# A change to a kernel

A Trainium2 kernel in Tile. Each change is traced through the code before it is run; then its result is given, and at the end why.

## The inputs

From the reference program:

~~~python
D_MODEL = 1024
BATCH = 1
SEQ = 1024
DEPTH = 1
CHUNK = 64
EPS = 1e-6
GLA_HEADS = 4
GLA_DK = 128
GLA_DV = 128
GLA_LOWRANK = 16
GLA_TAU = 16.0
GLA_QK = GLA_HEADS * GLA_DK
GLA_V = GLA_HEADS * GLA_DV
SGU_GROUPS = 4
SGU_GROUP_DIM = 128
SGU_BLOCK = 128
SGU_W = SGU_GROUPS * SGU_GROUP_DIM
PEER_HEADS = 8
PEER_DKEY = 256
PEER_NKEYS = 128
PEER_TOPK = 16
PEER_EXPERTS = PEER_NKEYS * PEER_NKEYS
PEER_TOKEN_BLOCK = 128
IN_COLS = (GLA_QK, GLA_QK, GLA_V, GLA_V, GLA_LOWRANK, SGU_W, SGU_W, D_MODEL, D_MODEL)
IN_WIDTH = sum(IN_COLS)
kernel_name = "hybrid_gla_sgu_peer_block"
_drawn_inputs = setup_inputs
def setup_inputs(seed: int = 0) -> dict:
    key = jax.random.key(seed)
    ks = jax.random.split(key, 24)
    f32 = jnp.float32
    L, D = DEPTH, D_MODEL
    nrm = lambda k, shape, scale: jax.random.normal(k, shape, f32) * scale
    return {
        "x": jax.random.normal(ks[0], (BATCH, SEQ, D), f32),
        "norm1_g": 1.0 + nrm(ks[1], (L, D), 0.02),
        "w_in": nrm(ks[2], (L, D, IN_WIDTH), D ** -0.5),
        "w_gate_up": nrm(ks[3], (L, GLA_LOWRANK, GLA_QK), GLA_LOWRANK ** -0.5),
        "b_gate": 1.0 + nrm(ks[4], (L, GLA_QK), 0.1),
        "gla_norm_g": 1.0 + nrm(ks[5], (L, GLA_V), 0.02),
        "sgu_ln_g": 1.0 + nrm(ks[6], (L, SGU_W), 0.02),
        "sgu_ln_b": nrm(ks[7], (L, SGU_W), 0.02),
        "sgu_w": nrm(ks[8], (L, SGU_GROUPS, SGU_BLOCK, SGU_BLOCK), 0.5 * SGU_BLOCK ** -0.5),
        "sgu_b": 1.0 + nrm(ks[9], (L, SGU_GROUPS, SGU_BLOCK), 0.02),
        "w_branch_a": nrm(ks[10], (L, GLA_V, D), GLA_V ** -0.5),
        "w_branch_b": nrm(ks[11], (L, SGU_W, D), SGU_W ** -0.5),
        "w_out": nrm(ks[12], (L, D, D), D ** -0.5),
        "norm2_g": 1.0 + nrm(ks[13], (L, D), 0.02),
        "peer_wq": nrm(ks[14], (L, D, PEER_HEADS * PEER_DKEY), D ** -0.5),
        "peer_k1": nrm(ks[15], (L, PEER_NKEYS, PEER_DKEY // 2), (PEER_DKEY // 2) ** -0.5),
        "peer_k2": nrm(ks[16], (L, PEER_NKEYS, PEER_DKEY // 2), (PEER_DKEY // 2) ** -0.5),
        "peer_u": nrm(ks[17], (L, PEER_EXPERTS, D), D ** -0.5),
        "peer_v": nrm(ks[18], (L, PEER_EXPERTS, D), PEER_HEADS ** -0.5),
        "final_g": 1.0 + nrm(ks[19], (D,), 0.02),
    }
def setup_inputs(seed=0):
    import zlib
    import numpy as np
    out = dict(_drawn_inputs(seed))
    spreads = {}
    factors = {'gla_norm_g': 64.664,
     'sgu_ln_g': 140.776,
     'sgu_ln_b': 138.804,
     'sgu_b': 65.345,
     'final_g': 22.737,
     'norm2_g': 20.09}
    for name, (base, spread) in spreads.items():
        noise = np.random.default_rng([zlib.crc32(name.encode()), seed]).standard_normal(out[name].shape)
        drawn = base * np.exp(spread * noise) if base else spread * noise
        out[name] = __import__('jax').numpy.asarray(drawn.astype(out[name].dtype))
    for name, factor in factors.items():
        out[name] = (out[name] * factor).astype(out[name].dtype)
    return out
~~~

## The kernel

This version passes the check below. Parts that the changes do not touch are left out, as marked.

~~~python
from contextlib import ExitStack
import concourse.bass as bass
import concourse.tile as tile
from concourse.ap import dram_disjoint_views
from concourse import mybir
from concourse.masks import make_identity
from concourse._compat import with_exitstack
F32 = mybir.dt.float32
F32R = mybir.dt.float32r
BF16 = mybir.dt.bfloat16
I32 = mybir.dt.int32
U32 = mybir.dt.uint32
# ... lines 13 to 17 left out
PSUM = bass.MemoryType.PSUM
DRAM = bass.MemoryType.DRAM
P = 128
T = 1024
D = 1024
DC = D // P
NBLK = T // P
EPS = 1e-6
HEADS = 8
TOPK = 16
HK = HEADS * TOPK
NEG = -3.0e38
GROUPS = ("ddd", "ddg", "gg")
HEAD = 24
GI = 3
# ... lines 33 to 38 left out
NCAND = sum(na * nb for _, na, nb in RECTS)
CH_SV, CH_K, CH_V, CH_R, CH_SU, CH_Q, CH_GA, CH_GB = 0, 4, 8, 12, 16, 20, 24, 32
@with_exitstack
def block_kernel(ctx: ExitStack, tc: tile.TileContext, a, out):
    nc = tc.nc
    kinds = "".join(GROUPS)
    DB = [b for b in range(NBLK) if kinds[b] == "d"]
    GB = [b for b in range(NBLK) if kinds[b] == "g"]
    NB = len(DB)
    TB = NB * P
    const = ctx.enter_context(tc.tile_pool(name="const", bufs=1))
    keep = ctx.enter_context(tc.tile_pool(name="keep", bufs=1))
# ... lines 51 to 59 stand in the diff
    eps_t = const.tile([P, 1], F32, name="eps_t")
    nc.vector.memset(eps_t, EPS)
    iota_f = const.tile([P, P], F32, name="iota_f")
    nc.gpsimd.iota(iota_f, pattern=[[1, P]], base=0, channel_multiplier=0,
                   allow_small_or_imprecise_dtypes=True)
    h_d = [dram.tile([P, D], F32, name=f"h_d{b}") for b in range(NBLK)]
    n2_d = [dram.tile([P, D], F32, name=f"n2_d{b}") for b in range(NBLK)]
    s_d = [dram.tile([P, 2 * HEADS, P], F32, name=f"s_d{b}") for b in range(NBLK)]
    idx_f, gate = {}, {}
    for b in range(NBLK):
        idx_f[b] = (fr if b in DB else keep).tile([P, HK], F32, name=f"idx_f{b}")
        gate[b] = keep.tile([P, HK], F32, name=f"gate{b}")
    g_d = {b: dram.tile([P * P, P], F32, name=f"g_d{b}") for b in DB}
# ... lines 73 to 79 stand in the diff
    S = {"state": state0}
    def mm_ps(name):
# ... lines 82 to 88 stand in the diff
        nc.vector.tensor_scalar(v, ss, scale, EPS, op0=ALU.mult, op1=ALU.add)
        s = pool.tile([P, n], F32, name=name + "s", tag=name + "s", bufs=2)
        nc.scalar.activation(s, v, AF.Sqrt)
        r = pool.tile([P, n], F32, name=name + "r", tag=name + "r", bufs=2)
        nc.vector.reciprocal(r, s)
        q = pool.tile([P, n], F32, name=name + "q", tag=name + "q", bufs=2)
        nc.vector.tensor_tensor(q, r, r, op=ALU.mult)
        nc.vector.tensor_tensor(q, q, v, op=ALU.mult)
        nc.vector.tensor_scalar(q, q, -0.5, 1.5, op0=ALU.mult, op1=ALU.add)
        nc.vector.tensor_tensor(r, r, q, op=ALU.mult)
        return r
    def rms_rows(pool, x, g, o, name):
        ss = pool.tile([P, 1], F32, name=name + "ss", tag=name + "ss", bufs=2)
        nc.scalar.activation(o, x, AF.Square, accum_out=ss)
        r = rstd_of(pool, ss, 1.0 / D, 1, name)
        nc.vector.scalar_tensor_tensor(o, x, r, g, op0=ALU.mult, op1=ALU.mult)
    def transpose_split(src, hi, lo, nch):
        for c0 in range(0, nch, 4):
            ps = sm_ps("tp")
            for c in range(4):
                nc.tensor.transpose(ps[:, c * P:(c + 1) * P], src[:, (c0 + c) * P:(c0 + c + 1) * P], ident)
# ... lines 110 to 122 stand in the diff
    nc.gpsimd.iota(dif, pattern=[[-1, P]], base=0, channel_multiplier=1,
                   allow_small_or_imprecise_dtypes=True)
    nc.vector.tensor_scalar(mask, dif, 0.0, None, op0=ALU.is_gt)
    nc.vector.memset(mask[64:128, 0:64], 0.0)
    ind = fr.tile([P, 2], F32, name="ind")
# ... lines 128 to 374 stand in the diff
        nc.vector.max_index(ix[:, 0:8], v[:, 0:8], s)
        s2 = tk.tile([P, P], F32, name="s2")
        nc.vector.match_replace(out=s2[:, :n], in_to_replace=v[:, 0:8], in_values=s, imm_value=NEG)
        nc.vector.max(v[:, 8:16], s2[:, :n])
        nc.vector.max_index(ix[:, 8:16], v[:, 8:16], s2[:, :n])
    def topk_steps(b):
        vals = tk.tile([P, HK], F32, name="vals")
        for h in range(HEADS):
            s = tk.tile([P, 2, P], F32, name="s")
            nc.sync.dma_start(s, s_d[b][:, 2 * h:2 * h + 2, :])
            v = tk.tile([P, 2, TOPK], F32, name="v")
            ix = tk.tile([P, 2, TOPK], U32, name="ix")
            for half in range(2):
                top16(v[:, half, :], ix[:, half, :], s[:, half, :])
            x = tk.tile([P, 2, TOPK], F32, name="xf")
            nc.vector.tensor_scalar(x[:, 0, :], ix[:, 0, :], 128.0, None, op0=ALU.mult)
# ... lines 391 to 407 left out
            for k in range(TOPK):
                junk = tk.tile([P, NCAND], F32, name="junk")
                nc.vector.scalar_tensor_tensor(
                    junk, iota_f[:, :NCAND], pf[:, k:k + 1], ci, op0=ALU.is_equal,
                    op1=ALU.mult, accum_out=idx_f[b][:, h * TOPK + k:h * TOPK + k + 1])
            yield 2.5
        g = gate[b].rearrange("p (h k) -> p h k", h=HEADS)
        vb = vals.rearrange("p (h k) -> p h k", h=HEADS)
        nc.vector.tensor_tensor(g, vb, vb[:, :, 0:1].to_broadcast([P, HEADS, TOPK]), op=ALU.subtract)
        nc.scalar.activation(gate[b], gate[b], AF.Exp)
        sm = tk.tile([P, HEADS], F32, name="sm")
        nc.vector.tensor_reduce(sm, g, axis=AX.X, op=ALU.add)
        rc = tk.tile([P, HEADS], F32, name="rc")
        nc.vector.reciprocal(rc, sm)
        nc.vector.tensor_tensor(g, g, rc.unsqueeze(2).to_broadcast([P, HEADS, TOPK]), op=ALU.mult)
        yield 1.0
    def zero_fill():
        for b in DB:
# ... lines 426 to 433 stand in the diff
        before = []
        for h in range(HEADS):
            adds = []
            for k in range(TOPK):
                c = h * TOPK + k
                add = nc.gpsimd.indirect_dma_start(out=g_v[b][k].rearrange("e (t o) -> (e t) o", o=1),
                                                   out_offset=bass.IndirectOffsetOnAxis(ap=sx[:, c:c + 1], axis=0),
                                                   in_=gate[b][:, c:c + 1], in_offset=None, compute_op=ALU.add).ins
                if k == 0:
                    for x in before:
                        tc.add_manual_dep(add, x.name, SYNC, reason="adds of the head before")
                else:
                    tc.add_manual_dep(add, adds[0].name, NOSYNC, reason="behind the first add of the head")
                adds.append(add)
            before = adds
            yield 16.8
    def finish(pool, b, acc, fg):
        o = pool.tile([P, D], F32, name="fo", tag="fo", bufs=2)
        rms_rows(pool, acc, fg, o, "rf")
        nc.sync.dma_start(out[b * P:(b + 1) * P, :], o)
    last = {}
    def paced(ins):
        if "act" in last:
            tc.add_manual_dep(ins.ins, last["act"].name, SYNC, reason="pace")
    def queued(ins, engine):
        if engine in last:
            tc.add_manual_dep(ins.ins, last[engine].name, NOSYNC, reason="pace")
    def gather_steps(gat):
# ... lines 462 to 465 left out
        def u_steps(b):
            ii = gat.tile([P, HK], I32, name="ii", bufs=2)
            nc.vector.tensor_copy(ii, idx_f[b])
            n2 = gat.tile([P, D], F32, name="gn2")
# ... lines 470 to 472 left out
            def dot():
                u, k = us.pop(0)
                queued(nc.vector.scalar_tensor_tensor(u, u, 1.0, n2, op0=ALU.mult, op1=ALU.mult,
                                                      accum_out=hv[:, k:k + 1]), "dve")
            for k in range(HK):
                u = gat.tile([P, D], F32, name="gu", bufs=3)
                paced(nc.gpsimd.indirect_dma_start(out=u, out_offset=None, in_=a["pu"],
                                                   in_offset=bass.IndirectOffsetOnAxis(ap=ii[:, k:k + 1], axis=0)))
                us.append((u, k))
# ... lines 482 to 486 left out
            w = gat.tile([P, HK], F32, name="w")
            nc.scalar.activation(w, hv, AF.Gelu_apprx_tanh)
            nc.vector.tensor_tensor(w, w, gate[b], op=ALU.mult)
            tp = sm_ps("wtp")
            nc.tensor.transpose(tp[:, 0:P], idx_f[b], ident)
            nc.tensor.transpose(tp[:, P:2 * P], w, ident)
            iT = gat.tile([P, P], I32, name="iT", bufs=2)
            nc.scalar.activation(iT, tp[:, 0:P], AF.Copy)
            wT = gat.tile([P, 32, 4], F32, name="wT", bufs=2)
            nc.scalar.activation(wT.rearrange("p t g -> p g t"), tp[:, P:2 * P].rearrange("p (g t) -> p g t", g=4),
                                 AF.Copy)
            ws[b] = (iT, wT)
# ... lines 499 to 505 stand in the diff
                for dh in range(2):
                    for g in range(4):
                        queued(nc.tensor.matmul(acc[32 * g:32 * g + 32, dh, :], z[:, g, 31 - r:63 - r],
                                                vs[g][:, dh * 512:(dh + 1) * 512], start=r == 0, stop=r == 31,
                                                tile_position=(0, 32 * g)), "pe")
            prev = None
            for r in range(32):
                vs = []
                for g in range(4):
                    v = gat.tile([P, D], F32, name="gv", bufs=GVB)
# ... lines 516 to 518 left out
                    vs.append(v)
                    yield 1.46
                if prev is not None:
# ... lines 522 to 525 left out
            res = gat.tile([P, D], F32, name="gres", tag="gu", bufs=3)
            nc.sync.dma_start(res, h_d[b])
            nc.vector.tensor_tensor(res, res, acc.rearrange("p a d -> p (a d)"), op=ALU.add)
# ... lines 529 to 534 left out
        for b in GB:
            its = [v_steps(b)] + ([tu_steps(b + 1)] if b + 1 in GB else [])
# ... lines 537 to 557 left out
    def pump(us):
        for q in queues:
            q.run(us)
    def drain():
        while any(q.its for q in queues):
            pump(10.0)
    def dense(pump, q_scat):
        TP = TB // 2 if TB > 512 else TB
        NP = TB // TP
        with tc.tile_pool(name="dn", bufs=1) as dn:
            nh = dn.tile([P, DC, TB], F32R, name="dnh")
            nl = dn.tile([P, DC, TB], F32R, name="dnl")
            acc = [dn.tile([P, D], F32, name=f"dacc{b}") for b in range(NB)]
            for bb in range(NB):
                n2 = dn.tile([P, D], F32, name="dn2", tag="raw", bufs=3)
                nc.sync.dma_start(n2, n2_d[DB[bb]])
                bl = slice(bb * P, (bb + 1) * P)
                transpose_split(n2, nh[:, :, bl], nl[:, :, bl], DC)
                nc.sync.dma_start(acc[bb], h_d[DB[bb]])
            def split(dst, src):
                raw = dn.tile([P, D], F32, name="raw", tag="raw", bufs=3)
                nc.sync.dma_start(raw, src)
                hi = dn.tile([P, D], F32R, name=dst + "h", tag=dst + "h", bufs=2 if dst == "u" else GI)
                lo = dn.tile([P, D], F32R, name=dst + "l", tag=dst + "l", bufs=2 if dst == "u" else GI)
# ... lines 582 to 600 left out
            def gated(i, A):
                G = dn.tile([P, NB, P], F32, name="G", bufs=2)
# ... lines 603 to 610 left out
            def v_phase(group):
                for b in range(NB):
                    bl = slice(b * P, (b + 1) * P)
# ... lines 614 to 626 left out
            while q_scat.its:
                q_scat.run(10.0)
            prev, cur = None, []
            for i in range(P):
# ... lines 631 to 636 left out
                if not cur and prev is not None:
                    v_phase(prev)
                vh, vl = split("v", a["pv"][i * P:(i + 1) * P, :])
                cur.append((ah, al, vh, vl))
# ... lines 641 to 643 left out
            for b in range(NB):
                nc.sync.dma_start(h_d[DB[b]], acc[b])
    def topk_then_scatter(bs):
        for b in bs:
# ... lines 648 to 665 stand in the diff
        drain()
    with tc.tile_pool(name="fin", bufs=2) as fin:
        fg = bcast_row(fin, a["gf"], D, "fg")
        for b in DB + GB:
            x = fin.tile([P, D], F32, name="fx")
            nc.sync.dma_start(x, h_d[b])
            finish(fin, b, x, fg)
def layouts(i):
# ... lines 674 to 676 left out
    def chunks(w):
        n = w.shape[1] // P
        return c(w.reshape(DC, P, n, P).transpose(2, 1, 0, 3))
    r = {k: np.asarray(v) for k, v in i.items()}
    w = r["w_in"][0]
    q, k, v, rr, al, su, sv, ga, gb = np.split(w, np.cumsum([512, 512, 512, 512, 16, 512, 512, 1024])[:8], axis=1)
    wt = chunks(np.concatenate([sv, k, v, rr, su, q, ga, gb], axis=1))
    wab = np.concatenate([r["w_branch_a"][0], r["w_branch_b"][0]], axis=0)
# ... lines 685 to 719 left out
~~~

## The check

Each version is built for the chip and then run in the instruction-level simulator with its race detector on. The run must end, and the outputs must be finite and agree with the reference within bounds. A version can fail by a data race, a semaphore race, a deadlock, NaN or inf, wrong values, a read of memory that it has not written, or a refusal by the build. The simulator fills memory that was never written with NaN and refuses most reads of bytes that still belong to an earlier tile. Tile gives a tile its slot at its first write; tiles of one tag take their slots in the order in which the code first writes them, while other ready work may be reordered; a deadlock over slots is found when the kernel is built. The race detector takes semaphore waits and drains, with what follows from them, as order. Queue order serves between TensorE's matmuls and transposes, except in the row-tile case below; on another engine it does not order a compute instruction's write after an earlier compute instruction's read, whatever the distance. It also counts as data races, when nothing orders them, two engines on one PSUM bank and 32-partition quadrant, reads included; two matmuls from different row tiles of one tiling mode into one bank and quadrant; and two Pool instructions in which different Q7 cores both read or both write the same 16 partitions, the cores being counted from each operand's start partition. A wait on an engine's compute instruction covers its earlier compute instructions. Most reads of SBUF or PSUM bytes last written under another tensor's name are refused, padding included.

## Change 1, to the kernel above

~~~diff
--- before.py
+++ after.py
@@ -51,9 +51,8 @@
     tk = ctx.enter_context(tc.tile_pool(name="tk", bufs=1))
     dram = ctx.enter_context(tc.tile_pool(name="dram", bufs=1, space=DRAM))
     pmm = ctx.enter_context(tc.tile_pool(name="pmm", bufs=4, space=PSUM))
-    psm = ctx.enter_context(tc.tile_pool(name="psm", bufs=2, space=PSUM))
-    pgv = ctx.enter_context(tc.tile_pool(name="pgv", bufs=1, space=PSUM))
     fx0 = ctx.enter_context(ExitStack())
+    pools = {"sm": fx0.enter_context(tc.tile_pool(name="psm", bufs=4, space=PSUM))}
     fr = fx0.enter_context(tc.tile_pool(name="fr", bufs=1))
     ident = const.tile([P, P], F32, name="ident")
     make_identity(nc, ident)
@@ -73,7 +72,8 @@
     g_v = {b: dram_disjoint_views(g_d[b], TOPK) for b in DB}
     col = const.tile([P, 1], F32, name="col")
     nc.gpsimd.iota(col, pattern=[[0, 1]], base=0, channel_multiplier=1, allow_small_or_imprecise_dtypes=True)
-    zero = fr.tile([P, D], F32, name="zero")
+    ZW = 256
+    zero = fr.tile([P, ZW], F32, name="zero")
     nc.vector.memset(zero, 0.0)
     state0 = fr.tile([P, 4, P], F32, name="state", tag="state", bufs=2)
     nc.vector.memset(state0, 0.0)
@@ -82,7 +82,7 @@
         t = pmm.tile([P, 512], F32, name=name, tag="mm")
         return t
     def sm_ps(name):
-        t = psm.tile([P, 512], F32, name=name, tag="sm")
+        t = pools["sm"].tile([P, 512], F32, name=name, tag="sm")
         return t
     def rstd_of(pool, ss, scale, n, name):
         v = pool.tile([P, n], F32, name=name + "v", tag=name + "v", bufs=2)
@@ -110,13 +110,10 @@
             pv = ps.rearrange("p (c t) -> p c t", c=4)
             nc.scalar.activation(hi[:, c0:c0 + 4, :], pv, AF.Copy)
             nc.vector.tensor_tensor(lo[:, c0:c0 + 4, :], pv, hi[:, c0:c0 + 4, :].bitcast(F32), op=ALU.subtract)
-    def bcast_row(pool, src, n, name, tag=None):
-        t = pool.tile([P, n], F32, name=name, tag=tag or name)
-        nc.sync.dma_start(t, src.to_broadcast([P, n]))
-        return t
     kT = const.tile([P, 2, P], F32, name="kT")
     nc.sync.dma_start(kT, a["kT"])
-    wga = fr.tile([17, 512], F32, name="wga")
+    wgb = fr.tile([33, 512], F32, name="wgb")
+    wga = wgb[0:17, :]
     nc.sync.dma_start(wga, a["w_ga"])
     mask = fr.tile([P, P], F32, name="mask")
     dif = fr.tile([P, P], F32, name="dif")
@@ -128,247 +125,290 @@
     nc.vector.memset(ind, 0.0)
     nc.vector.memset(ind[0:64, 0:1], 1.0)
     nc.vector.memset(ind[64:128, 1:2], 1.0)
-    def front(g0, nb, pump):
-        TG = nb * P
-        with ExitStack() as fx:
-            fp = fx.enter_context(tc.tile_pool(name=f"fp{g0}", bufs=1))
-            wp = fx.enter_context(tc.tile_pool(name=f"wp{g0}", bufs=2))
-            wk = fx.enter_context(tc.tile_pool(name=f"wk{g0}", bufs=2))
-            def load_w(src, c0, n):
-                hi = wp.tile([P, DC, n * P], F32R, name="whi", tag="whi")
-                lo = wp.tile([P, DC, n * P], F32R, name="wlo", tag="wlo")
-                for j in range(n):
-                    raw = wp.tile([P, DC, P], F32, name="wraw", tag="wraw", bufs=2)
-                    nc.sync.dma_start(raw, src[c0 + j])
+    def bcast_row(pool, src, n, name, tag=None):
+        t = pool.tile([P, n], F32, name=name, tag=tag or name)
+        nc.sync.dma_start(t, src.to_broadcast([P, n]))
+        return t
+    wal = fr.tile([P, DC, 16], F32, name="wal")
+    nc.sync.dma_start(wal, a["walr"])
+    bs = wgb[32:33, :]
+    nc.sync.dma_start(bs, a["sgu_b"])
+    wsp = fr.tile([P, 4, P], F32, name="wsp")
+    nc.sync.dma_start(wsp, a["sgu_wT"])
+    nc.vector.memset(wsp[64:128, :, 0:64], 0.0)
+    ones = fr.tile([33, P], F32, name="ones")
+    nc.vector.memset(ones, 1.0)
+    ones1 = ones[32:33, :]
+    lng = bcast_row(fr, a["ln_g"], 512, "lng")
+    lnb = bcast_row(fr, a["ln_b"], 512, "lnb")
+    gout = bcast_row(fr, a["gla_g"], 512, "gout")
+    nc.vector.tensor_scalar(gout, gout, 0.5, None, op0=ALU.mult)
+    def front_all(groups, pump, after_first, after_group):
+        TGM = max(len(g) for g in groups) * P
+        fx = ExitStack()
+        fp = fx.enter_context(tc.tile_pool(name="fp", bufs=1))
+        wp = fx.enter_context(tc.tile_pool(name="wp", bufs=2))
+        wk = fx.enter_context(tc.tile_pool(name="wk", bufs=2))
+        def load_w(src, c0, n):
+            hi = wp.tile([P, DC, n * P], F32R, name="whi", tag="whi")
+            lo = wp.tile([P, DC, n * P], F32R, name="wlo", tag="wlo")
+            for j in range(n):
+                raw = wp.tile([P, DC, P], F32, name="wraw", tag="wraw", bufs=2)
+                nc.sync.dma_start(raw, src[c0 + j])
+                sl = slice(j * P, (j + 1) * P)
+                nc.scalar.activation(hi[:, :, sl], raw, AF.Copy)
+                nc.vector.tensor_tensor(lo[:, :, sl], raw, hi[:, :, sl].bitcast(F32), op=ALU.subtract)
+            return hi, lo
+        def mm3(ps, lh, ll, rh, rl, n, first=True, last=True):
+            for c in range(n):
+                nc.tensor.matmul(ps, lh(c), rh(c), start=first and c == 0, stop=False)
+                nc.tensor.matmul(ps, lh(c), rl(c), start=False, stop=False)
+                nc.tensor.matmul(ps, ll(c), rh(c), start=False, stop=last and c == n - 1)
+        def pair(name, tag, n, TG, bufs=1):
+            hi = fp.tile([P, n, TGM], F32R, name=name + "h", tag=tag + "h", bufs=bufs)
+            lo = fp.tile([P, n, TGM], F32R, name=name + "l", tag=tag + "l", bufs=bufs)
+            return hi[:, :, :TG], lo[:, :, :TG]
+        def proj_nat(G, src, c0, evac, m):
+            mh, ml = m
+            for half in range(2):
+                hi, lo = load_w(src, c0 + 2 * half, 2)
+                for b in range(G["nb"]):
+                    bl = slice(b * P, (b + 1) * P)
+                    ps = mm_ps("pn")
+                    mm3(ps[:, :256], lambda c: mh[:, c, bl], lambda c: ml[:, c, bl],
+                        lambda c: hi[:, c, :], lambda c: lo[:, c, :], DC)
+                    evac(b, slice(half * 256, (half + 1) * 256), ps[:, :256])
+        def proj_tr(G, src, c0, n, evac, m):
+            mh, ml = m
+            TG = G["TG"]
+            for c2 in range(0, n, 2):
+                hi, lo = load_w(src, c0 + c2, 2)
+                for j in range(2):
                     sl = slice(j * P, (j + 1) * P)
-                    nc.scalar.activation(hi[:, :, sl], raw, AF.Copy)
-                    nc.vector.tensor_tensor(lo[:, :, sl], raw, hi[:, :, sl].bitcast(F32), op=ALU.subtract)
-                return hi, lo
-            def mm3(ps, lh, ll, rh, rl, n, first=True, last=True):
-                for c in range(n):
-                    nc.tensor.matmul(ps, lh(c), rh(c), start=first and c == 0, stop=False)
-                    nc.tensor.matmul(ps, lh(c), rl(c), start=False, stop=False)
-                    nc.tensor.matmul(ps, ll(c), rh(c), start=False, stop=last and c == n - 1)
-            g1 = bcast_row(fp, a["g1"], D, "g1", tag="grow")
-            nh = fp.tile([P, DC, TG], F32R, name="nh", tag="nh")
-            nl = fp.tile([P, DC, TG], F32R, name="nl", tag="nl")
-            for b in range(nb):
-                xr = wk.tile([P, D], F32, name="xr", tag="row", bufs=3)
-                nc.sync.dma_start(xr, a["x"][(g0 + b) * P:(g0 + b + 1) * P, :])
-                n1 = wk.tile([P, D], F32, name="n1", tag="row", bufs=3)
+                    ps = mm_ps("pt")
+                    mm3(ps[:, :TG], lambda c: hi[:, c, sl], lambda c: lo[:, c, sl],
+                        lambda c: mh[:, c, :], lambda c: ml[:, c, :], DC)
+                    evac(c2 + j, ps[:, :TG])
+        def w5(name):
+            t = wk.tile([P, 512], F32, name=name, tag="w5", bufs=4)
+            return t
+        def row(name):
+            t = wk.tile([P, D], F32, name=name, tag="row", bufs=3)
+            return t
+        def per_block(G, name, tag):
+            return [fp.tile([P, 512], F32, name=name, tag=f"{tag}{b}") for b in range(G["nb"])]
+        def start_group(G):
+            G["n1"] = pair("n1", "n", DC, G["TG"], 2)
+            g1 = bcast_row(fp, a["g1"], D, "g1", "grow")
+            for b in range(G["nb"]):
+                t0 = (G["g0"] + b) * P
+                xr = row("xr")
+                nc.sync.dma_start(xr, a["x"][t0:t0 + P, :])
+                n1 = row("n1")
                 rms_rows(wk, xr, g1, n1, "r1")
                 bl = slice(b * P, (b + 1) * P)
-                transpose_split(n1, nh[:, :, bl], nl[:, :, bl], DC)
-            def proj_nat(c0, evac):
-                for half in range(2):
-                    hi, lo = load_w(a["wt"], c0 + 2 * half, 2)
-                    for b in range(nb):
-                        bl = slice(b * P, (b + 1) * P)
-                        ps = mm_ps("pn")
-                        mm3(ps[:, :256], lambda c: nh[:, c, bl], lambda c: nl[:, c, bl],
-                            lambda c: hi[:, c, :], lambda c: lo[:, c, :], DC)
-                        evac(b, half, ps[:, :256])
-            def proj_tr(src, c0, n, evac, mh=None, ml=None):
-                mh, ml = (nh, nl) if mh is None else (mh, ml)
-                for c2 in range(0, n, 2):
-                    hi, lo = load_w(src, c0 + c2, 2)
-                    for j in range(2):
-                        sl = slice(j * P, (j + 1) * P)
-                        ps = mm_ps("pt")
-                        mm3(ps[:, :TG], lambda c: hi[:, c, sl], lambda c: lo[:, c, sl],
-                            lambda c: mh[:, c, :], lambda c: ml[:, c, :], DC)
-                        evac(c2 + j, ps[:, :TG])
-            ybh = fp.tile([P, 4, TG], F32R, name="ybh", tag="ya")
-            ybl = fp.tile([P, 4, TG], F32R, name="ybl", tag="yb")
-            yah = fp.tile([P, 4, TG], F32R, name="yah", tag="yc")
-            yal = fp.tile([P, 4, TG], F32R, name="yal", tag="yd")
-            with tc.tile_pool(name=f"sg{g0}", bufs=1) as sg:
-                bs = sg.tile([1, 512], F32, name="bs")
-                nc.sync.dma_start(bs, a["sgu_b"])
-                wsp = sg.tile([P, 4, P], F32, name="wsp")
-                nc.sync.dma_start(wsp, a["sgu_wT"])
-                nc.vector.memset(wsp[64:128, :, 0:64], 0.0)
-                ones1 = sg.tile([1, P], F32, name="ones1")
-                nc.vector.memset(ones1, 1.0)
-                lng = bcast_row(sg, a["ln_g"], 512, "lng")
-                lnb = bcast_row(sg, a["ln_b"], 512, "lnb")
-                sv = [sg.tile([P, 512], F32, name=f"sv{b}") for b in range(nb)]
-                proj_nat(CH_SV, lambda b, half, ps: nc.scalar.activation(
-                    sv[b][:, half * 256:(half + 1) * 256], ps, AF.Gelu_apprx_tanh))
-                su = sg.tile([P, 4, TG], F32, name="su")
-                proj_tr(a["wt"], CH_SU, 4, lambda c, ps: nc.scalar.activation(
-                    su[:, c, :], ps, AF.Gelu_apprx_tanh))
-                for b in range(nb):
-                    st = wk.tile([P, 6], F32, name="st", tag="st")
-                    nc.vector.bn_stats(st, sv[b])
-                    mv = wk.tile([P, 2], F32, name="mv", tag="mv")
-                    nc.vector.bn_aggr(mv, st)
-                    r = rstd_of(wk, mv[:, 1:2], 1.0, 1, "rv")
-                    vn = wk.tile([P, 512], F32, name="vn", tag="w5", bufs=3)
-                    nc.vector.tensor_scalar(vn, sv[b], mv[:, 0:1], r, op0=ALU.subtract, op1=ALU.mult)
-                    nc.vector.tensor_tensor(vn, vn, lng, op=ALU.mult)
-                    nc.vector.tensor_tensor(vn, vn, lnb, op=ALU.add)
-                    ps = sm_ps("mix")
-                    nc.tensor.matmul(ps, ones1, bs, start=True, stop=False)
-                    for g in range(4):
-                        nc.tensor.matmul(ps[:, g * P:(g + 1) * P], vn[:, g * P:(g + 1) * P], wsp[:, g, :],
-                                         start=False, stop=g == 3)
-                    bl = slice(b * P, (b + 1) * P)
-                    yb = wk.tile([P, 4, P], F32, name="yb", tag="w5", bufs=3)
-                    nc.vector.tensor_tensor(yb, ps.rearrange("p (g t) -> p g t", g=4), su[:, :, bl], op=ALU.mult)
-                    nc.scalar.activation(ybh[:, :, bl], yb, AF.Copy)
-                    nc.vector.tensor_tensor(ybl[:, :, bl], yb, ybh[:, :, bl].bitcast(F32), op=ALU.subtract)
-                    pump(6)
-            with tc.tile_pool(name=f"gl{g0}", bufs=1) as gl:
-                gout = bcast_row(gl, a["gla_g"], 512, "gout")
-                nc.vector.tensor_scalar(gout, gout, 0.5, None, op0=ALU.mult)
-                alr = gl.tile([17, TG], F32, name="alr")
-                nc.vector.memset(alr, 1.0)
-                wal = gl.tile([P, DC, 16], F32, name="wal")
-                nc.sync.dma_start(wal, a["walr"])
-                wah = wp.tile([P, DC, P], F32R, name="wah", tag="whi")
-                wall = wp.tile([P, DC, P], F32R, name="wall", tag="wlo")
-                nc.scalar.activation(wah, nh[:, :, 0:P].bitcast(F32), AF.Copy, scale=0.0)
-                nc.scalar.activation(wall, nh[:, :, 0:P].bitcast(F32), AF.Copy, scale=0.0)
-                nc.scalar.activation(wah[:, :, 0:16], wal, AF.Copy)
-                nc.vector.tensor_tensor(wall[:, :, 0:16], wal, wah[:, :, 0:16].bitcast(F32), op=ALU.subtract)
-                ps = mm_ps("pa")
-                mm3(ps[:, :TG], lambda c: wah[:, c, :], lambda c: wall[:, c, :],
-                    lambda c: nh[:, c, :], lambda c: nl[:, c, :], DC)
-                nc.scalar.activation(alr[0:16, :], ps[0:16, :TG], AF.Copy)
-                qT = gl.tile([P, 4, TG], F32, name="qT")
-                proj_tr(a["wt"], CH_Q, 4, lambda c, ps: nc.scalar.activation(
-                    qT[:, c, :], ps, AF.Copy, scale=float(P) ** -0.5))
-                kn = [gl.tile([P, 512], F32, name=f"kn{b}") for b in range(nb)]
-                vv = [gl.tile([P, 512], F32, name=f"vv{b}") for b in range(nb)]
-                rs = [gl.tile([P, 512], F32, name=f"rs{b}") for b in range(nb)]
-                proj_nat(CH_K, lambda b, half, ps: nc.scalar.activation(
-                    kn[b][:, half * 256:(half + 1) * 256], ps, AF.Copy))
-                proj_nat(CH_V, lambda b, half, ps: nc.scalar.activation(
-                    vv[b][:, half * 256:(half + 1) * 256], ps, AF.Copy))
-                def r_evac(b, half, ps):
-                    sl = slice(half * 256, (half + 1) * 256)
-                    th = wk.tile([P, 256], F32, name="th", tag="th")
-                    nc.scalar.activation(th, ps, AF.Tanh, scale=0.5)
-                    nc.vector.scalar_tensor_tensor(rs[b][:, sl], th, 1.0, ps, op0=ALU.add, op1=ALU.mult)
-                    nc.vector.tensor_tensor(rs[b][:, sl], rs[b][:, sl], gout[:, sl], op=ALU.mult)
-                proj_nat(CH_R, r_evac)
-                for b in range(nb):
-                    bl = slice(b * P, (b + 1) * P)
-                    zp = sm_ps("zp")
-                    nc.tensor.matmul(zp, alr[:, bl], wga, start=True, stop=True)
-                    la = wk.tile([P, 512], F32, name="la", tag="w5", bufs=3)
-                    nc.scalar.activation(la, zp, AF.Abs)
-                    nc.scalar.activation(la, la, AF.Exp, scale=-1.0)
-                    nc.scalar.activation(la, la, AF.Ln, bias=1.0)
-                    nc.vector.scalar_tensor_tensor(la, zp, 0.0, la, op0=ALU.min, op1=ALU.subtract)
-                    sp = sm_ps("sp")
-                    nc.tensor.matmul(sp, mask, la, start=True, stop=True)
-                    kd = wk.tile([P, 512], F32, name="kd", tag="w5", bufs=3)
-                    nc.scalar.activation(kd, sp, AF.Exp, scale=1.0 / 16.0)
-                    nc.vector.tensor_tensor(kd, kd, kn[b], op=ALU.mult)
-                    tp = sm_ps("tot")
-                    for h in range(4):
-                        nc.tensor.matmul(tp[:, h * 2:h * 2 + 2], la[:, h * P:(h + 1) * P], ind,
-                                         start=True, stop=True)
-                    dec = wk.tile([P, 8], F32, name="dec", tag="dec")
-                    nc.scalar.activation(dec, tp[:, 0:8], AF.Exp, scale=1.0 / 16.0)
-                    op = sm_ps("op")
-                    for ch in range(2):
-                        c64 = slice(ch * 64, ch * 64 + 64)
-                        kv = sm_ps("kv")
-                        for h in range(4):
-                            nc.tensor.matmul(kv[:, h * P:(h + 1) * P], kd[c64, h * P:(h + 1) * P],
-                                             vv[b][c64, h * P:(h + 1) * P], start=True, stop=True)
-                        new = fr.tile([P, 4, P], F32, name="state", tag="state", bufs=2)
-                        for h in range(4):
-                            nc.vector.scalar_tensor_tensor(new[:, h, :], S["state"][:, h, :],
-                                                           dec[:, h * 2 + ch:h * 2 + ch + 1],
-                                                           kv[:, h * P:(h + 1) * P], op0=ALU.mult, op1=ALU.add)
-                        S["state"] = new
-                        for h in range(4):
-                            nc.tensor.matmul(op[c64, h * P:(h + 1) * P],
-                                             qT[:, h, b * P + ch * 64:b * P + ch * 64 + 64], new[:, h, :],
-                                             start=True, stop=True)
-                    ss = wk.tile([P, 4], F32, name="oss", tag="oss")
-                    ya = wk.tile([P, 512], F32, name="ya", tag="w5", bufs=3)
-                    for h in range(4):
-                        nc.scalar.activation(ya[:, h * P:(h + 1) * P], op[:, h * P:(h + 1) * P], AF.Square,
-                                             accum_out=ss[:, h:h + 1])
-                    r = rstd_of(wk, ss, 1.0 / P, 4, "ro")
-                    for h in range(4):
-                        hs = slice(h * P, (h + 1) * P)
-                        nc.vector.scalar_tensor_tensor(ya[:, hs], op[:, hs], r[:, h:h + 1], rs[b][:, hs],
-                                                       op0=ALU.mult, op1=ALU.mult)
-                    transpose_split(ya, yah[:, :, bl], yal[:, :, bl], 4)
-                    pump(6)
-            with tc.tile_pool(name=f"mg{g0}", bufs=1) as mg:
-                mh = mg.tile([P, DC, TG], F32R, name="mh")
-                ml = mg.tile([P, DC, TG], F32R, name="ml")
-                for c2 in range(0, DC, 2):
-                    tgs = {}
-                    for br, base in ((0, CH_GA), (1, CH_GB)):
-                        wh, wl = load_w(a["wt"], base + c2, 2)
-                        for j in range(2):
-                            sl = slice(j * P, (j + 1) * P)
-                            pg = mm_ps("pg")
-                            mm3(pg[:, :TG], lambda c: wh[:, c, sl], lambda c: wl[:, c, sl],
-                                lambda c: nh[:, c, :], lambda c: nl[:, c, :], DC)
-                            tg = wk.tile([P, TG], F32, name="tg", tag="tg", bufs=5)
-                            nc.scalar.activation(tg, pg[:, :TG], AF.Tanh, scale=0.5)
-                            tgs[br, j] = tg
-                    wh, wl = load_w(a["wab"], c2, 2)
-                    for j in range(2):
-                        sl = slice(j * P, (j + 1) * P)
-                        for br, yh, yl in ((0, yah, yal), (1, ybh, ybl)):
-                            pb = mm_ps("pb")
-                            mm3(pb[:, :TG], lambda c: wh[:, br * 4 + c, sl], lambda c: wl[:, br * 4 + c, sl],
-                                lambda c: yh[:, c, :], lambda c: yl[:, c, :], 4)
-                            tg = tgs[br, j]
-                            nc.vector.scalar_tensor_tensor(tg, tg, 1.0, pb[:, :TG], op0=ALU.add, op1=ALU.mult)
-                        u0, u1 = tgs[0, j], tgs[1, j]
-                        nc.vector.tensor_tensor(u0, u0, u1, op=ALU.add)
-                        nc.scalar.activation(mh[:, c2 + j, :], u0, AF.Copy)
-                        nc.vector.tensor_tensor(ml[:, c2 + j, :], u0, mh[:, c2 + j, :].bitcast(F32),
-                                                op=ALU.subtract)
-                    pump(6)
-                ht = [fp.tile([P, D], F32, name=f"ht{b}", tag="y" + "abc"[b]) for b in range(nb)]
-                for b in range(nb):
-                    nc.sync.dma_start(ht[b], a["x"][(g0 + b) * P:(g0 + b + 1) * P, :])
-                for q4 in range(4):
-                    hi, lo = load_w(a["wo"], 2 * q4, 2)
-                    sl = slice(q4 * 256, (q4 + 1) * 256)
-                    for b in range(nb):
-                        bl = slice(b * P, (b + 1) * P)
-                        ps = mm_ps("po")
-                        mm3(ps[:, :256], lambda c: mh[:, c, bl], lambda c: ml[:, c, bl],
-                            lambda c: hi[:, c, :], lambda c: lo[:, c, :], DC)
-                        nc.vector.scalar_tensor_tensor(ht[b][:, sl], ps[:, :256], 0.5, ht[b][:, sl],
-                                                       op0=ALU.mult, op1=ALU.add)
-                g2 = bcast_row(fp, a["g2"], D, "g2", tag="grow")
-                n2h = fp.tile([P, DC, TG], F32R, name="n2h", tag="nh")
-                n2l = fp.tile([P, DC, TG], F32R, name="n2l", tag="nl")
-                for b in range(nb):
-                    bl = slice(b * P, (b + 1) * P)
-                    nc.sync.dma_start(h_d[g0 + b], ht[b])
-                    n2 = wk.tile([P, D], F32, name="n2", tag="row", bufs=3)
-                    rms_rows(wk, ht[b], g2, n2, "r2")
-                    nc.sync.dma_start(n2_d[g0 + b], n2)
-                    transpose_split(n2, n2h[:, :, bl], n2l[:, :, bl], DC)
+                transpose_split(n1, G["n1"][0][:, :, bl], G["n1"][1][:, :, bl], DC)
+            G["sv"] = per_block(G, "sv", "s")
+            proj_nat(G, a["wt"], CH_SV, lambda b, sl, ps: nc.scalar.activation(
+                G["sv"][b][:, sl], ps, AF.Gelu_apprx_tanh), G["n1"])
+        def sgu_block(G, b):
+            sv, su, (ybh, ybl) = G["sv"][b], G["su"], G["yb"]
+            st = wk.tile([P, 6], F32, name="st", tag="st")
+            nc.vector.bn_stats(st, sv)
+            mv = wk.tile([P, 2], F32, name="mv", tag="mv")
+            nc.vector.bn_aggr(mv, st)
+            r = rstd_of(wk, mv[:, 1:2], 1.0, 1, "rv")
+            vn = w5("vn")
+            nc.vector.tensor_scalar(vn, sv, mv[:, 0:1], r, op0=ALU.subtract, op1=ALU.mult)
+            nc.vector.tensor_tensor(vn, vn, lng, op=ALU.mult)
+            nc.vector.tensor_tensor(vn, vn, lnb, op=ALU.add)
+            ps = sm_ps("mix")
+            nc.tensor.matmul(ps, ones1, bs, start=True, stop=False)
+            for g in range(4):
+                nc.tensor.matmul(ps[:, g * P:(g + 1) * P], vn[:, g * P:(g + 1) * P], wsp[:, g, :],
+                                 start=False, stop=g == 3)
+            bl = slice(b * P, (b + 1) * P)
+            t = w5("yb")
+            yb = t.rearrange("p (g t) -> p g t", g=4)
+            nc.vector.tensor_tensor(yb, ps.rearrange("p (g t) -> p g t", g=4), su[:, :, bl], op=ALU.mult)
+            nc.scalar.activation(ybh[:, :, bl], yb, AF.Copy)
+            nc.vector.tensor_tensor(ybl[:, :, bl], yb, ybh[:, :, bl].bitcast(F32), op=ALU.subtract)
+        def decay_block(G, b):
+            bl = slice(b * P, (b + 1) * P)
+            zp = sm_ps("zp")
+            nc.tensor.matmul(zp, G["alr"][:, bl], wga, start=True, stop=True)
+            la = w5("la")
+            nc.scalar.activation(la, zp, AF.Abs)
+            nc.scalar.activation(la, la, AF.Exp, scale=-1.0)
+            nc.scalar.activation(la, la, AF.Ln, bias=1.0)
+            nc.vector.scalar_tensor_tensor(la, zp, 0.0, la, op0=ALU.min, op1=ALU.subtract)
+            sp = sm_ps("sp")
+            nc.tensor.matmul(sp, mask, la, start=True, stop=True)
+            nc.scalar.activation(G["kd"][b], sp, AF.Exp, scale=1.0 / 16.0)
+            tp = sm_ps("tot")
+            for h in range(4):
+                nc.tensor.matmul(tp[:, h * 2:h * 2 + 2], la[:, h * P:(h + 1) * P], ind, start=True, stop=True)
+            dec = fp.tile([P, 8], F32, name="dec", tag=f"dec{b}")
+            nc.scalar.activation(dec, tp[:, 0:8], AF.Exp, scale=1.0 / 16.0)
+            G["dec"].append(dec)
+        def state_block(G, b):
+            kd, vv, dec = G["kd"][b], G["vv"][b], G["dec"][b]
+            op = sm_ps("op")
+            for ch in range(2):
+                c64 = slice(ch * 64, ch * 64 + 64)
+                kv = sm_ps("kv")
+                for h in range(4):
+                    nc.tensor.matmul(kv[:, h * P:(h + 1) * P], kd[c64, h * P:(h + 1) * P],
+                                     vv[c64, h * P:(h + 1) * P], start=True, stop=True)
+                new = fr.tile([P, 4, P], F32, name="state", tag="state", bufs=2)
+                for h in range(4):
+                    nc.vector.scalar_tensor_tensor(new[:, h, :], S["state"][:, h, :],
+                                                   dec[:, h * 2 + ch:h * 2 + ch + 1],
+                                                   kv[:, h * P:(h + 1) * P], op0=ALU.mult, op1=ALU.add)
+                S["state"] = new
+                for h in range(4):
+                    nc.tensor.matmul(op[c64, h * P:(h + 1) * P],
+                                     G["qT"][:, h, b * P + ch * 64:b * P + ch * 64 + 64], new[:, h, :],
+                                     start=True, stop=True)
+            ss = wk.tile([P, 4], F32, name="oss", tag="oss")
+            on = vv
+            for h in range(4):
+                nc.scalar.activation(on[:, h * P:(h + 1) * P], op[:, h * P:(h + 1) * P], AF.Square,
+                                     accum_out=ss[:, h:h + 1])
+            r = rstd_of(wk, ss, 1.0 / P, 4, "ro")
+            for h in range(4):
+                hs = slice(h * P, (h + 1) * P)
+                nc.scalar.activation(on[:, hs], op[:, hs], AF.Copy, scale=r[:, h:h + 1])
+        def branches(G):
+            TG, nb, n1 = G["TG"], G["nb"], G["n1"]
+            su = fp.tile([P, 4, TGM], F32, name="su", tag="q")
+            G["su"] = su[:, :, :TG]
+            proj_tr(G, a["wt"], CH_SU, 4, lambda c, ps: nc.scalar.activation(
+                G["su"][:, c, :], ps, AF.Gelu_apprx_tanh), n1)
+            alr = fp.tile([17, TGM], F32, name="alr")
+            nc.vector.memset(alr, 1.0)
+            wah = wp.tile([P, DC, P], F32R, name="wah", tag="whi")
+            wall = wp.tile([P, DC, P], F32R, name="wall", tag="wlo")
+            nc.scalar.activation(wah, n1[0][:, :, 0:P].bitcast(F32), AF.Copy, scale=0.0)
+            nc.scalar.activation(wall, n1[0][:, :, 0:P].bitcast(F32), AF.Copy, scale=0.0)
+            nc.scalar.activation(wah[:, :, 0:16], wal, AF.Copy)
+            nc.vector.tensor_tensor(wall[:, :, 0:16], wal, wah[:, :, 0:16].bitcast(F32), op=ALU.subtract)
+            ps = mm_ps("pa")
+            mm3(ps[:, :TG], lambda c: wah[:, c, :], lambda c: wall[:, c, :],
+                lambda c: n1[0][:, c, :], lambda c: n1[1][:, c, :], DC)
+            nc.scalar.activation(alr[0:16, :TG], ps[0:16, :TG], AF.Copy)
+            G["alr"], G["dec"] = alr, []
+            G["kd"] = per_block(G, "kd", "kd")
+            G["yb"] = pair("yb", "yb", 4, TG)
+            for b in range(nb):
+                decay_block(G, b)
+                sgu_block(G, b)
+                pump(3)
+            G["vv"] = per_block(G, "vv", "vv")
+            proj_nat(G, a["wt"], CH_V, lambda b, sl, ps: nc.scalar.activation(G["vv"][b][:, sl], ps, AF.Copy), n1)
+            proj_nat(G, a["wt"], CH_K, lambda b, sl, ps: nc.vector.tensor_tensor(
+                G["kd"][b][:, sl], G["kd"][b][:, sl], ps, op=ALU.mult), n1)
+            qT = fp.tile([P, 4, TGM], F32, name="qT", tag="q")
+            G["qT"] = qT
+            proj_tr(G, a["wt"], CH_Q, 4, lambda c, ps: nc.scalar.activation(
+                qT[:, c, :TG], ps, AF.Copy, scale=float(P) ** -0.5), n1)
+            for b in range(nb):
+                state_block(G, b)
+                pump(3)
+            G["rs"] = per_block(G, "rs", "s")
+            def r_evac(b, sl, ps):
+                th = wk.tile([P, 256], F32, name="th", tag="th")
+                nc.scalar.activation(th, ps, AF.Tanh, scale=0.5)
+                rs = G["rs"][b][:, sl]
+                nc.vector.scalar_tensor_tensor(rs, th, 1.0, ps, op0=ALU.add, op1=ALU.mult)
+                nc.vector.tensor_tensor(rs, rs, gout[:, sl], op=ALU.mult)
+            proj_nat(G, a["wt"], CH_R, r_evac, n1)
+            G["ya"] = pair("ya", "ya", 4, TG)
+            for b in range(nb):
+                bl = slice(b * P, (b + 1) * P)
+                nc.vector.tensor_tensor(G["vv"][b], G["vv"][b], G["rs"][b], op=ALU.mult)
+                transpose_split(G["vv"][b], G["ya"][0][:, :, bl], G["ya"][1][:, :, bl], 4)
+                pump(3)
+        def merge(G):
+            TG, nb, n1 = G["TG"], G["nb"], G["n1"]
+            (yah, yal), (ybh, ybl) = G["ya"], G["yb"]
+            mh, ml = pair("m", "n", DC, TG, 2)
+            for c2 in range(0, DC, 2):
+                tgs = {}
+                for br, base in ((0, CH_GA), (1, CH_GB)):
+                    def g_evac(j, ps):
+                        tg = wk.tile([P, TGM], F32, name="tg", tag="tg", bufs=6)
+                        nc.scalar.activation(tg[:, :TG], ps, AF.Tanh, scale=0.5)
+                        tgs[br, j] = tg[:, :TG]
+                    proj_tr(G, a["wt"], base + c2, 2, g_evac, n1)
+                wh, wl = load_w(a["wab"], c2, 2)
+                for j in range(2):
+                    sl = slice(j * P, (j + 1) * P)
+                    for br, yh, yl in ((0, yah, yal), (1, ybh, ybl)):
+                        pb = mm_ps("pb")
+                        mm3(pb[:, :TG], lambda c: wh[:, br * 4 + c, sl], lambda c: wl[:, br * 4 + c, sl],
+                            lambda c: yh[:, c, :], lambda c: yl[:, c, :], 4)
+                        tg = tgs[br, j]
+                        nc.vector.scalar_tensor_tensor(tg, tg, 1.0, pb[:, :TG], op0=ALU.add, op1=ALU.mult)
+                    u0, u1 = tgs[0, j], tgs[1, j]
+                    nc.vector.tensor_tensor(u0, u0, u1, op=ALU.add)
+                    nc.scalar.activation(mh[:, c2 + j, :], u0, AF.Copy)
+                    nc.vector.tensor_tensor(ml[:, c2 + j, :], u0, mh[:, c2 + j, :].bitcast(F32),
+                                            op=ALU.subtract)
+                    pump(9)
+            ht = [fp.tile([P, D], F32, name="ht", tag=("yah", "yal", "ybh")[b]) for b in range(nb)]
+            for b in range(nb):
+                t0 = (G["g0"] + b) * P
+                nc.sync.dma_start(ht[b], a["x"][t0:t0 + P, :])
+            for q2 in range(2):
+                def o_evac(b, sl, ps):
+                    hs = ht[b][:, q2 * 512 + sl.start:q2 * 512 + sl.stop]
+                    nc.vector.scalar_tensor_tensor(hs, ps, 0.5, hs, op0=ALU.mult, op1=ALU.add)
+                proj_nat(G, a["wo"], 4 * q2, o_evac, (mh, ml))
+                pump(9)
+            G["n2"] = []
+            g2 = bcast_row(fp, a["g2"], D, "g2", "grow")
+            for b in range(nb):
+                nc.sync.dma_start(h_d[G["g0"] + b], ht[b])
+                n2 = row("n2")
+                rms_rows(wk, ht[b], g2, n2, "r2")
+                nc.sync.dma_start(n2_d[G["g0"] + b], n2)
+                G["n2"].append(n2)
+        def queries(G):
+            TG, nb = G["TG"], G["nb"]
+            n2h, n2l = pair("n2", "n", DC, TG, 2)
+            for b in range(nb):
+                bl = slice(b * P, (b + 1) * P)
+                transpose_split(G["n2"][b], n2h[:, :, bl], n2l[:, :, bl], DC)
             def q_evac(c, ps):
                 h, half = divmod(c, 2)
-                qp = wk.tile([P, TG], F32, name="qp", tag="tg", bufs=5)
-                nc.scalar.activation(qp, ps, AF.Copy)
+                qp = wk.tile([P, TGM], F32, name="qp", tag="tg", bufs=6)
+                nc.scalar.activation(qp[:, :TG], ps, AF.Copy)
                 sps = sm_ps("sps")
                 for b in range(nb):
                     nc.tensor.matmul(sps[:, b * P:(b + 1) * P], qp[:, b * P:(b + 1) * P], kT[:, half, :],
                                      start=True, stop=True)
-                sc = wk.tile([P, nb, P], F32, name="sc", tag="tg", bufs=5)
-                nc.scalar.activation(sc, sps[:, :TG].rearrange("p (b k) -> p b k", b=nb), AF.Copy)
+                sc = wk.tile([P, TGM], F32, name="sc", tag="tg", bufs=6)
+                nc.scalar.activation(sc[:, :TG], sps[:, :TG], AF.Copy)
                 for b in range(nb):
-                    nc.sync.dma_start(s_d[g0 + b][:, c, :], sc[:, b, :])
+                    nc.sync.dma_start(s_d[G["g0"] + b][:, c, :], sc[:, b * P:(b + 1) * P])
                 pump(3)
-            proj_tr(a["wq"], 0, 2 * HEADS, q_evac, n2h, n2l)
+            proj_tr(G, a["wq"], 0, 2 * HEADS, q_evac, (n2h, n2l))
+        Gs, g0 = [], 0
+        for ks in groups:
+            Gs.append({"g0": g0, "nb": len(ks), "TG": len(ks) * P})
+            g0 += len(ks)
+        start_group(Gs[0])
+        for n, G in enumerate(Gs):
+            branches(G)
+            merge(G)
+            if n == 0:
+                after_first()
+            if n + 1 < len(Gs):
+                start_group(Gs[n + 1])
+            queries(G)
+            after_group(G)
+        return fx
     def top16(v, ix, s):
         n = s.shape[-1]
         nc.vector.max(v[:, 0:8], s)
@@ -426,8 +466,8 @@
             gv = g_d[b].rearrange("(p r) t -> p (r t)", p=P)
             for q in range(4):
                 n = P * P // 4
-                nc.sync.dma_start(gv[:, q * n:(q + 1) * n].rearrange("p (r e) -> p r e", e=D),
-                                  zero.unsqueeze(1).to_broadcast([P, n // D, D]))
+                nc.sync.dma_start(gv[:, q * n:(q + 1) * n].rearrange("p (r e) -> p r e", e=ZW),
+                                  zero.unsqueeze(1).to_broadcast([P, n // ZW, ZW]))
     def scatter_steps(b):
         sx = keep.tile([P, HK], I32, name="sx", tag="sx", bufs=NB)
         nc.vector.tensor_scalar(sx, idx_f[b], float(P), col, op0=ALU.mult, op1=ALU.add)
@@ -499,7 +539,7 @@
             yield 0
         def v_steps(b):
             iT, wT = ws[b]
-            acc = pgv.tile([P, 2, 512], F32, name="gacc")
+            acc = pools["gv"].tile([P, 2, 512], F32, name="gacc")
             def products(r, vs):
                 z = wz[r % 2]
                 nc.scalar.activation(z[:, :, 31:32], wT[:, r, :].unsqueeze(2), AF.Copy)
@@ -648,18 +688,17 @@
             yield from topk_steps(b)
             q_scat.its.append(scatter_steps(b))
     q_topk, q_scat, q_gat = Queue(RATE_TOPK), Queue(RATE_SCAT, turns=True), Queue(RATE_GATHER)
-    g0 = 0
-    for ks in GROUPS:
-        nb = len(ks)
-        front(g0, nb, pump)
-        if g0 == 0:
-            zero_fill()
-        q_topk.its.append(topk_then_scatter([b for b in range(g0, g0 + nb) if b in DB]))
-        g0 += nb
+    def after_group(G):
+        q_topk.its.append(topk_then_scatter([b for b in range(G["g0"], G["g0"] + G["nb"]) if b in DB]))
+    fx = front_all(GROUPS, pump, zero_fill, after_group)
     while q_topk.its:
         pump(10.0)
+    fx.close()
     fx0.close()
-    with tc.tile_pool(name="gat", bufs=1) as gat:
+    with tc.tile_pool(name="gat", bufs=1) as gat, \
+            tc.tile_pool(name="psm2", bufs=2, space=PSUM) as psm, \
+            tc.tile_pool(name="pgv", bufs=1, space=PSUM) as pgv:
+        pools["sm"], pools["gv"] = psm, pgv
         q_gat.its.append(gather_steps(gat))
         dense(pump, q_scat)
         last.clear()
~~~

### Trace

1. Hunks in order.
 - Pools: `psm` grows to 4 banks inside `fx0`; `psm2` (2) and `pgv` open at the end.
 - `zero` narrows to 256 columns.
 - `sm_ps` goes through `pools["sm"]`.
 - `wga` becomes rows 0 to 16 of `wgb` [33, 512], and `bs` is its row 32.
 - `wal`, `wsp`, `ones`, `lng`, `lnb`, `gout` move into `fr`.
 - `front` becomes `front_all`: one `fp`/`wp`/`wk` for all groups, with tags `nh`/`nl` (bufs 2), `row` (3), `w5` (4), `tg` (6), `q`, `s{b}`, `kd{b}`, `vv{b}`, `yah` to `ybl`. `start_group(next)` is placed before `queries(G)`.
 - `zero_fill` uses ZW; `v_steps` uses `pools["gv"]`.
 - The tail closes `fx`, then `fx0`.

2. PSUM. During the front, `pmm` 4 + `psm` 4 = 8 banks. Later, `pmm` 4 + `psm2` 2 + `gacc` [P, 2, 512] at 2 banks = 8. The PSUM page gives 8 banks, so this fits. The stack order is wk, wp, fp, fr, psm, which is last in, first out.

3. SBUF, in bytes per partition, with small tiles rounded to 32. `GROUPS` is 3, 3, 2 blocks, so TGM = 384.
 - `fp`: `n` pairs 4 x 12288 = 49152; `s` 6144; `grow` 4096; `q` 6144; `alr` 1536; `dec` 96; `kd` 6144; `vv` 6144; `yb` 12288; `ya` 12288. Sum 104032.
 - `wp`: 16384 + 16384 + 8192 = 40960.
 - `wk`: 12288 + 8192 + 9216 + 2048 = 31744, plus 21 small tags x 64 = 1344. Sum 33088.
 - `fr`: zero 1024, state 4096, wgb 2048, mask and dif 1024, ind 32, wal 512, wsp 2048, ones 512, three rows 6144, five `idx_f` 2560. Sum 20000.
 - `keep`: 1536 + 4096 + 2560 = 8192. `const`: about 2112.
 
 The total is 208384 against about 208 KiB (the Trainium skill's SBUF page), leaving about 4,400 for `tk`. Its printed tiles take 512 + 1024 + 3 x 128 + 512, two 32-byte ones and `junk` of NCAND x 4. Its other tiles and NCAND are left out, so the total is tight but not shown to overflow.

4. Are the packed constants legal? `nc.tensor.matmul(ps, ones1, bs, start=True, stop=False)` has both operands starting at partition 32, with K = 1. The start partition is a legal row position, and both agree. The next four matmuls use all 128 rows, which is a different tiling mode, so the rule about different row tiles of one mode is not met. `ones` is written by a memset over 33 rows from 0, `bs` by its own DMA. Rows 17 to 31 of `wgb` have no reader.

5. `start=True` over 512 columns clears and writes the whole bank; the group matmuls then add in columns g*128. The values are as before.

6. `zero_fill`: n = 4096, ZW = 256, so 16 repeats of 256 columns, four times, cover 16384 columns. It runs after `merge` of group 0, and the first scatter is queued only after `queries`. Coverage and program order hold.

7. The new arithmetic in the state branch. `kd` is exp, then multiplied by K from PSUM in place. The output overwrites `vv[b]` with op * r only after both kv matmuls read it. Then `vv * rs` follows, where rs = (tanh + 1) * r * gout with gout halved. That is the same product as before. One PSUM input per vector instruction holds in each case.

8. Tag reuse inside one group. `su` is last read in `sgu_block` before `qT` is written; `sv` ends there too, before `rs`. `ht` uses `yah`, `yal`, `ybh`, whose readers are the `pb` matmuls before it; [P, 1024] takes 4096 of 6144 bytes. In `merge` four `tg` tiles are live out of 6 slots. `state_block` holds `op` plus one or two `kv`, within 4 `sm` slots. Nothing sticks here.

9. The `n` pairs, bufs 2. Group 0: n1(0) in slot 0, m(0) in slot 1. `start_group(Gs[1])` asks for n1(1): slot 0 is free once the gate projections of group 0 have finished. `queries(Gs[0])` asks for n2(0): slot 1 is free after the `wo` projection. By code order n1(1) comes before n2(0). By itself this rotation is consistent.

10. The `row` tag, bufs 3. In `start_group(Gs[0])` xr and n1 alternate for three blocks: six tiles, each released once its normalisation or transpose is done. The end of `merge(Gs[0])` then runs, for b = 0, 1, 2:
 `n2 = row("n2")`
 `rms_rows(wk, ht[b], g2, n2, "r2")`
 `nc.sync.dma_start(n2_d[G["g0"] + b], n2)`
 `G["n2"].append(n2)`
 Three tiles, three slots. Their last readers are no longer here: `transpose_split(G["n2"][b], ...)` stands in `queries`. After b = 2 all three slots are held.

11. What comes next in code? With n = 0, `after_first()`, then `start_group(Gs[1])`, whose first row tile is `xr = row("xr")`, written by a DMA. All three slots are held by the `n2` tiles, so it needs the slot of one of them. That slot comes free only when the four-column transposes of n2[0] in `queries(Gs[0])` have read it.

12. Could the scheduler pull those transposes forward? They write `ps = sm_ps("tp")`, tag `sm`. In code order the `sm` tiles of `start_group(Gs[1])` come first: two `tp` tiles for each of three blocks. Tiles of one tag get their first write in code order, so the n2[0] transpose cannot write its `tp` before the n1(1) ones are written. Those read `n1` of group 1, which is computed by `rms_rows` from `xr`, which has no slot. The loop is closed:
 xr(1) waits on release of n2[0]; that waits on its transposes; their PSUM tile waits on the `tp` tiles of n1(1); those wait on xr(1).
 A second edge of the same kind exists: n2h(0) is written after n1h(1) under tag `nh`. Four `sm` slots do not help, since the order of first writes, not the number of slots, blocks.

13. Does the last group escape, or a small one? With n = 2 nothing is started, and with n = 1 the cycle forms again (three n2 tiles, then xr of group 2). Group 0 already reaches it, independently of timing, because GROUPS[0] has three blocks.

14. The remaining places. `idx_f` of the direct blocks lies in `fr` and is read at the first step of `scatter_steps`; `Queue` is left out, so when that step runs is not visible, and the last such top-k is queued before group 2. `gacc` is created inside the open `pgv`. Neither yields a fault on the printed lines.

15. Weighing. The space total is tight but shows no overflow. The operands are legal and the values unchanged. The slot cycle over `row`, with `sm` and `nh` behind it, exists on every schedule and is found at the build, before anything runs. The forecast is a deadlock: the first `xr` of group 1 against the three held `n2` tiles.

Verdict before the run: it deadlocks (chance of passing: 4 in 100).

### Result

The version deadlocked.

~~~text
DeadlockException: Deadlock detected!
Tile alr_9717 (needed by I-9718, InstMemset from kernel.py::289) is waiting for a slot of tag 'alr' (without tag= or offset=, a tile's tag is its name) of pool 'fp' (bufs=1); all of that tag's slots are held by alr_3934.
Tile xr_2837 (needed by I-2838, InstDMACopy from kernel.py::206) is waiting for a slot of tag 'row' of pool 'wk' (bufs=3); all of that tag's slots are held by n2_2763, n2_2780, n2_2797.
Tile whi_3153 (needed by I-3157, InstActivation from kernel.py::159) is waiting for a slot of tag 'whi' (without tag= or offset=, a tile's tag is its name) of pool 'wp' (bufs=2); all of that tag's slots are held by whi_2933, whi_3021.
Tile wraw_3237 (needed by I-3238, InstDMACopy from kernel.py::157) is waiting for a slot of tag 'wraw' (without tag= or offset=, a tile's tag is its name) of pool 'wp' (bufs=2); all of that tag's slots are held by wraw_3155, wraw_3159.
Tile g2_7990 (needed by I-7991, InstDMACopy from kernel.py::130) is waiting for a slot of tag 'grow' of pool 'fp' (bufs=1); all of that tag's slots are held by g1_2835.
If the tiles on a line above must be live at the same time, raise bufs= for their tag or give some of them another tag.
  line 755, in kernel: with tile.TileContext(nc) as tc:
~~~

## Trying a fix

Steps 10 to 12 found this fault: `xr_2837` is the first `row` tile of group 1, and `n2_2763`, `n2_2780` and `n2_2797` hold all three slots until `queries(Gs[0])`. Their transposes must move ahead of `start_group(Gs[1])`, which also mends the `sm` and `nh` order.

~~~diff
--- before.py
+++ after.py
@@ -367,5 +367,5 @@
                 proj_nat(G, a["wo"], 4 * q2, o_evac, (mh, ml))
                 pump(9)
-            G["n2"] = []
+            G["n2"] = pair("n2", "n", DC, TG, 2)
             g2 = bcast_row(fp, a["g2"], D, "g2", "grow")
             for b in range(nb):
@@ -374,11 +374,9 @@
                 rms_rows(wk, ht[b], g2, n2, "r2")
                 nc.sync.dma_start(n2_d[G["g0"] + b], n2)
-                G["n2"].append(n2)
+                bl = slice(b * P, (b + 1) * P)
+                transpose_split(n2, G["n2"][0][:, :, bl], G["n2"][1][:, :, bl], DC)
         def queries(G):
             TG, nb = G["TG"], G["nb"]
-            n2h, n2l = pair("n2", "n", DC, TG, 2)
-            for b in range(nb):
-                bl = slice(b * P, (b + 1) * P)
-                transpose_split(G["n2"][b], n2h[:, :, bl], n2l[:, :, bl], DC)
+            n2h, n2l = G["n2"]
             def q_evac(c, ps):
                 h, half = divmod(c, 2)
~~~

Each `n2` frees its `row` slot before group 1 starts. The two `nh` and `nl` slots rotate n1(0), m(0), n2(0), n1(1), m(1), and each waits only for readers earlier in the code. No bytes are added, and `start_group` still precedes `queries`. The remaining risk is a second fault that the build stop hid, such as `idx_f` being read after `fr` closes, where `Queue` is left out. That weighs moderately. Chance of passing: 77 in 100.

The patched version passed the check.

The run confirms that the slots rotate and that the build ends; it also showed no second fault, though the patched version was not run on a chip. The patch cures the fault. `start_group` still precedes the query projections, and only the `n2` transposes give up their place behind it. The forecast's worry about `idx_f` rested on the left-out `Queue`; this run met no fault there.

## Why change 1 failed

The rule that decides the case comes from the check's description: tiles of one tag are first written in code order. A last reader therefore cannot run ahead when its own output tile stands behind a tile that waits for the slot.

Before the change, `front` transposed each `n2` in the loop that made it, so no `row` tile lived into the next group.

On a chip. The build stops while the instructions are being ordered, so no program exists and nothing reaches a chip.

The trace in hindsight. Steps 10 to 12 decided it.

The cycle would form with two blocks as well: `xr` would take the third slot and the `n1` beside it would find none. Step 14 is inexact in "queued before group 2": `start_group(Gs[2])` stands before the `after_group(G)` of group 1, so only the later stages of group 2 come after it.

The SBUF sum in step 3 recounts to 208384, with about 4,400 left. Whether the rest fits in that space rested on left-out `tk` tiles and NCAND. The patched version keeps those pools and fits, which settles that doubt.

To carry over. When a software pipeline moves the next group's start ahead of this group's last stage, list the tiles still live across it and count them with the next group's tiles of each tag. Then check that the readers that free them need no tile of a tag whose earlier first writes wait on that slot.
